# A change to a kernel

A Trainium2 kernel in Tile. Each change is traced through the code before it is run; then its result is given, and at the end why.

## The inputs

From the reference program:

~~~python
D_MODEL = 1024
BATCH = 1
SEQ = 1024
DEPTH = 1
HEAD_DIM = 64
W_FOX = (D_MODEL * 3 // 8) // HEAD_DIM * HEAD_DIM
N_HEADS_FOX = W_FOX // HEAD_DIM
CONV_CH = D_MODEL // 4
W_DIL = D_MODEL - W_FOX - CONV_CH
N_HEADS_DIL = W_DIL // HEAD_DIM
DILATION_PAIRS = ((128, 1), (512, 4), (2048, 16))
CONV_K = 31
FFN_CONV_K = 3
D_FF = ((8 * D_MODEL // 3 + 127) // 128) * 128
Q_BLOCK = 128
EPS = 1e-6
OFF_QA = 0
OFF_KA = OFF_QA + W_FOX
OFF_VA = OFF_KA + W_FOX
OFF_FA = OFF_VA + W_FOX
OFF_QB = OFF_FA + N_HEADS_FOX
OFF_KB = OFF_QB + W_DIL
OFF_VB = OFF_KB + W_DIL
OFF_GV = OFF_VB + W_DIL
OFF_GG = OFF_GV + CONV_CH
N_IN = OFF_GG + CONV_CH
kernel_name = 'hybrid_fox_dilated_conformer_convffn'
_first_inputs = setup_inputs
_narrow_inputs = setup_inputs
~~~

The reference program's inputs, by name, type and shape:

~~~text
x: float32 [1, 1024, 1024]
ln1_g: float32 [1, 1024]
w_in: float32 [1, 1024, 2822]
b_forget: float32 [1, 6]
g_out_fox: float32 [1, 384]
g_out_dil: float32 [1, 384]
conv_w: float32 [1, 31, 256]
conv_b: float32 [1, 256]
cnorm_g: float32 [1, 256]
cnorm_b: float32 [1, 256]
w_o: float32 [1, 1024, 1024]
ln2_g: float32 [1, 1024]
w_up: float32 [1, 1024, 5632]
ffn_conv_w: float32 [1, 3, 5632]
ffn_conv_b: float32 [1, 5632]
w_down: float32 [1, 2816, 1024]
g_final: float32 [1024]
~~~

## The kernel

This version passes the check below. Parts that the changes do not touch are left out, as marked.

~~~python
from itertools import chain
from contextlib import ExitStack, nullcontext
import concourse.bass as bass
import concourse.tile as tile
from concourse import mybir
from concourse._compat import with_exitstack
F32 = mybir.dt.float32
F32R = mybir.dt.float32r
BF16 = mybir.dt.bfloat16
AF = mybir.ActivationFunctionType
ALU = mybir.AluOpType
PSUM = bass.MemoryType.PSUM
P = 128
S = 1024
D = 1024
DT = D // P
NT = S // P
HALF = 512
NFOX = 6
NPAIR = 3
DFF = 2816
NFF = DFF // P
EPS = 1e-6
BIG = 1e30
WS = (2, 2, 0.6, 2, 0.6, 2, 0.6, 2)
WT = (1.4, 1.0, 1.8, 1.4, 1.4, 1.4, 2.2, 0.2)
TOTAL = sum(WS) + sum((n // 2 + 1) * w for n, w in enumerate(WT))
AHEAD = (3, 1, 1), 2
F1 = (9, 12, 14, 18, 21, 23, 27, 30)
F3 = (2, 4, 6, 14, 1, 6, 10)
FE = (0, 6, 6, 5)
ORD = (1, 6, 7, 5, 4, 2, 3)
UORD = (1, 6, 5, 3, 2, 7, 4)
PARTS = ((0, 1, 2), (3, 4, 5), (6, 7, 8))
NPR = sum(len(g) for g in PARTS)
LAST = 2 * NPR
NL = NFF - LAST
C_LN1, C_LN2, C_GF, C_GFOX, C_GDIL = 0, 8, 16, 24, 27
C_CB, C_CNG, C_CNB, C_CW = 30, 32, 34, 36
C_FW = C_CW + 62
C_FB = C_FW + 3 * 44
C_BF = C_FB + 44
N_PAR = C_BF + NFOX
@with_exitstack
def hybrid_trunk(ctx: ExitStack, tc: tile.TileContext, xT, par, win, wvf, wo, wup, wdn,
                 tri, ident, dtab, outT):
    nc = tc.nc
    V, A, G, T = nc.vector, nc.scalar, nc.gpsimd, nc.tensor
    cp = ctx.enter_context(tc.tile_pool(name="cp", bufs=1))
    wp = ctx.enter_context(tc.tile_pool(name="wp", bufs=4))
    ap_ = ctx.enter_context(tc.tile_pool(name="ap", bufs=16))
    dram = ctx.enter_context(tc.tile_pool(name="dram", bufs=1, space=bass.MemoryType.DRAM))
    A.preload_act_table_set("natural_log_exp_and_others")
    prm = cp.tile([P, N_PAR], F32, name="prm")
    onf = cp.tile([P, P], F32, name="onf")
    V.memset(onf, 1.0)
    epst = cp.tile([P, 1], F32, name="epst")
    V.memset(epst, EPS)
    def ln_exp_set():
        tc.keep_in_program_order(A.preload_act_table_set("natural_log_exp_and_others"))
    def col(c):
        return prm[:, c:c + 1]
    def act_tile(name, dt=F32R):
        return ap_.tile([P, S], dt, tag="act", name=name, bufs=16)
    def pair_tile(name, shape=None, dt=F32R):
        return ap_.tile(shape or [P, S], dt, tag="pair", name=name, bufs=8)
    def load_w(src, kt, name, hi_eng=None):
        with tc.high_priority():
            raw = wp.tile([P, 4, P], F32, tag="raw", name=f"raw_{name}", bufs=2)
            nc.sync.dma_start(raw[:, 0:kt, :], src)
            hi = wp.tile([P, 4, P], F32R, tag="wh", name=f"wh_{name}", bufs=3)
            lo = wp.tile([P, 4, P], F32R, tag="wl", name=f"wl_{name}", bufs=3)
# ... lines 73 to 80 left out
    def load_chunk(src, kt, name, **kw):
        w = []
        for k0 in range(0, kt, 4):
            n = min(4, kt - k0)
            w += load_w(src[:, k0:k0 + n, :], n, f"{name}_{k0}", **kw)
        return w
    def mm3(ps, w, x, sl, first, last, **kw):
        wh, wl = w
        xh, xl = x
        T.matmul(ps, lhsT=wh, rhs=xh[:, sl], start=first, stop=False, **kw)
        T.matmul(ps, lhsT=wh, rhs=xl[:, sl], start=False, stop=False, **kw)
        T.matmul(ps, lhsT=wl, rhs=xh[:, sl], start=False, stop=last, **kw)
    def mm_gen(ps, ws, xs, sl):
        n = len(ws)
        for i in range(n):
            mm3(ps, ws[i], xs[i], sl, i == 0, i == n - 1)
            yield
    def drain(gen):
        for _ in gen:
            pass
    def mm_all(ps, ws, xs, sl):
        drain(mm_gen(ps, ws, xs, sl))
    def colsum(ps, *srcs):
        for n, o in enumerate(srcs):
            T.matmul(ps, lhsT=onf, rhs=o, start=n == 0, stop=n == len(srcs) - 1)
    def rsqrt(out, ps, n_mean, v, t):
        A.activation(t, ps, AF.Ln, scale=1.0 / n_mean, bias=epst)
        V.tensor_scalar(v, ps, -0.5 / n_mean, -0.5 * EPS, op0=ALU.mult, op1=ALU.add)
        A.activation(out, t, AF.Exp, scale=-0.5)
        V.tensor_mul(t, out, out)
        V.tensor_mul(t, t, v)
        V.scalar_tensor_tensor(out, t, 1.5, out, op0=ALU.add, op1=ALU.mult)
    HS = [slice(0, HALF), slice(HALF, S)]
    xh_ = [[], []]
    def X(e, i, sl=slice(0, HALF)):
        return xh_[i][e // 2][:, e % 2, sl]
    YORD = (6, 7, 0, 1, 2, 3, 4, 5)
    with ExitStack() as cb_:
        bp = cb_.enter_context(tc.tile_pool(name="bp", bufs=1))
        g1c = bp.tile([P, DT], F32, name="g1c")
        A.dma_start(g1c, par[:, C_LN1:C_LN1 + DT])
        A.dma_start(prm, par)
        idf = bp.tile([P, P], F32, name="idf")
        A.dma_start(idf, ident)
        trf = bp.tile([P, P], F32, tag="tr", name="trf", bufs=1)
        A.dma_start(trf, tri)
        idb = [bp.tile([P, P], BF16, name=f"idb{r}") for r in range(2)]
        mkb = [bp.tile([P, P], BF16, name=f"mkb{r}") for r in range(2)]
        ps1 = cb_.enter_context(tc.tile_pool(name="ps1", bufs=2, space=PSUM))
        def sp_tile(name, shape=None, dt=F32):
            return bp.tile(shape or [P, S], dt, tag="sp", name=name, bufs=6)
        def y_tile(name):
            return bp.tile([P, S], F32, tag="y", name=name, bufs=4)
        def mm_ps(name):
            return ps1.tile([P, HALF], F32, tag="mm", name=name, bufs=2)
        def s_ps(name):
            return ps1.tile([P, HALF], F32, tag="sc", name=name, bufs=5)
        def pt_ps(name):
            return ps1.tile([P, HALF], F32, tag="sc", name=name, bufs=5)
        def half_rsqrt(out, ps, n_mean, name):
            v = bp.tile([P, HALF], F32, tag="ph", name=f"{name}v", bufs=2)
            t = bp.tile([P, HALF], F32, tag="pl", name=f"{name}t", bufs=2)
            rsqrt(out, ps, n_mean, v, t)
        order = (12, 14, 13, 15)
        xs = []
        acc = bp.tile([P, S], F32, tag="cbA", name="xacc", bufs=1)
# ... lines 147 to 149 left out
        for k in range(DT):
# ... lines 151 to 169 left out
            else:
                if k % 2 == 1:
                    sq = bp.tile([P, 2, S], F32, tag="VS", name=f"sq{k}", bufs=3)
                A.activation(sq[:, k % 2], xr, AF.Square)
                V.tensor_add(acc, acc, sq[:, k % 2])
        r1b = cp.tile([P, S], F32, tag="rb", name="r1b", bufs=1)
# ... lines 176 to 184 left out
        r1c = bp.tile([P, NT], F32, name="r1c")
# ... lines 186 to 197 left out
        def gates1():
            for dst, wi in ((us[1], 13), (gsg[1], 15)):
                w = load_chunk(win[wi], 8, f"w{wi}")
                for i in range(2):
                    ps = mm_ps(f"g{wi}_{i}")
                    drain(between(mm_gen(ps, w, xs, HS[i]), taps, 2))
                    V.tensor_mul(dst[:, HS[i]], ps, r1b[:, HS[i]])
        def gate_mul(c):
            A.activation(gsg[c], gsg[c], AF.Sigmoid)
            ln_exp_set()
            V.tensor_mul(us[c], us[c], gsg[c])
        def conv_taps(c):
            wc, u, y = C_CW + 31 * c, us[c], yc[c]
            V.tensor_scalar(y, u, col(wc + 30), col(C_CB + c), op0=ALU.mult, op1=ALU.add)
            yield
            for d in range(1, 31):
                V.scalar_tensor_tensor(y[:, d:], u[:, 0:S - d], col(wc + 30 - d), y[:, d:],
                                       op0=ALU.mult, op1=ALU.add)
                yield
        def between(gen, taps, every):
            for n, x in enumerate(gen):
                if n % every == every - 1:
                    next(taps, None)
                yield x
# ... lines 222 to 230 left out
        fg = bp.tile([P, NT, NFOX], F32, name="fg")
        VS = [bp.tile([P, NT, 4, 64], F32R, tag="VS", name=f"VS{p}", bufs=3) for p in range(NPAIR)]
        gate_mul(0)
        taps = conv_taps(0)
        for t in range(NT):
# ... lines 236 to 242 left out
            vf = bp.tile([P, 390], F32, tag="ev", name=f"vf{t}", bufs=2)
# ... lines 244 to 251 left out
        def proj_q(pr, out):
            QH, QL = pair_tile(f"QH{pr}"), pair_tile(f"QL{pr}")
            out["Q"] = (QH, QL)
            w = load_chunk(win[pr if pr < 3 else pr + 3], 8, f"wq{pr}")
            for i in range(2):
                ps = mm_ps(f"qps{pr}_{i}")
                yield from mm_gen(ps, w, xs, HS[i])
                qs = bp.tile([P, HALF], F32, tag="ev", name=f"qs{pr}_{i}", bufs=2)
                V.scalar_tensor_tensor(qs, ps, -0.125, r1b[:, HS[i]], op0=ALU.mult, op1=ALU.mult)
                h = HS[i]
                A.copy(QH[:, h], qs)
                G.tensor_sub(QL[:, h], qs, QH[:, h].bitcast(F32))
        def proj_k(pr, out):
            KH, KL = pair_tile(f"KH{pr}"), pair_tile(f"KL{pr}")
            out["K"] = (KH, KL)
            w = load_chunk(win[pr + 3 if pr < 3 else pr + 6], 8, f"wk{pr}")
            for i in range(2):
# ... lines 269 to 273 left out
                ks = bp.tile([P, HALF], F32, tag="ev", name=f"ks{pr}_{i}", bufs=2)
# ... lines 275 to 278 left out
        def proj_v(pr, out):
            VSp = bp.tile([P, NT, 4, 64], F32R, tag="VS", name=f"VS{pr}", bufs=3)
# ... lines 281 to 283 left out
            def turn_v(i, vs):
                tp = pt_ps(f"vtp{pr}_{i}")
                for j in range(4):
                    T.transpose(tp[:, P * j:P * j + P], vs[:, P * j:P * j + P], idf)
                src = tp.rearrange("p (t h d) -> p t h d", t=4, d=64)
                hi = VSp[:, 4 * i:4 * i + 4, 0::3, :]
                A.copy(hi, src)
                V.tensor_sub(VSp[:, 4 * i:4 * i + 4, 1:3, :], src, hi.bitcast(F32))
            for i in range(2):
                ps = mm_ps(f"vtps{pr}_{i}")
                yield from mm_gen(ps, w, xs, HS[i])
                vs = bp.tile([P, HALF], F32, tag="ev", name=f"vs{pr}_{i}", bufs=2)
# ... lines 296 to 300 left out
        def proj(pr, out):
            yield from proj_q(pr, out)
            if pr >= 3:
                yield from proj_v(pr, out)
            else:
                out["V"] = VS[pr]
            yield from proj_k(pr, out)
        def attention(pr, a, bias, fox, y, ahead):
# ... lines 309 to 311 left out
            den = [bp.tile([P, 8], F32, tag="den", name=f"den{pr}_{f}", bufs=3) for f in range(2)]
            def scores(qi):
                nk = P * (qi + 1)
                qsl = slice(P * qi, nk)
                heads = [(h, slice(64 * h, 64 * h + 64)) for h in range(2)]
                mn = [None, None]
                for h, _ in heads:
                    ws[qi, h] = sp_tile(f"w{pr}_{qi}_{h}")
                for c0 in range(0, nk, HALF):
                    m = min(HALF, nk - c0)
                    ks = slice(c0, c0 + m)
                    nm = f"{pr}_{qi}_{c0}"
                    ps = [s_ps(f"s{nm}_{h}") for h in range(2)]
                    diag = fox and c0 + m == nk
                    terms = ((QH, KH), (QL, KH), (QH, KL))
                    for n, (q, k) in enumerate(terms):
                        for h, ro in heads:
                            T.matmul(ps[h][:, 0:m], lhsT=q[ro, qsl], rhs=k[ro, ks],
                                     start=n == 0, stop=n == 2 and not diag)
                    if diag:
                        for r in range(2):
                            for h, ro in heads:
                                T.matmul(ps[h][:, m - P:m], lhsT=mkb[r][ro], rhs=idb[r][ro],
                                         start=False, stop=r == 1)
                    for h, _ in heads:
                        m2 = bp.tile([P, 1], F32, tag="mn", name=f"mn{nm}_{h}", bufs=8)
                        b = bias[h][:, ks] if fox else bias[h][:, S - nk + c0:S - nk + c0 + m]
                        V.tensor_tensor_reduce(out=ws[qi, h][:, ks], in0=ps[h][:, 0:m], in1=b, scale=1.0,
                                               scalar=3.0e38 if mn[h] is None else mn[h],
                                               op0=ALU.add, op1=ALU.min, accum_out=m2)
                        mn[h] = m2
                for h, _ in heads:
                    w = ws[qi, h]
                    A.activation(w[:, 0:nk], w[:, 0:nk], AF.Exp, scale=-1.0, bias=mn[h],
                                 accum_out=den[qi // 4][:, 4 * h + qi % 4:4 * h + qi % 4 + 1])
                yield WS[qi]
            def sums(f):
                V.reciprocal(den[f], den[f])
                tp = pt_ps(f"rdp{pr}_{f}")
                T.transpose(tp[0:8, 0:P], den[f], idf)
                row = bp.tile([8, P], F32, tag="tr", name=f"row{pr}_{f}", bufs=1)
                A.copy(row, tp[0:8, 0:P])
                nc.sync.dma_start(rdd[pr][f], row)
            def divide(i):
                r = bp.tile([P, 256], F32, tag="rdb", name=f"rdb{pr}_{i}", bufs=1)
                for h in range(2):
                    n = 4 * h + 2 * (i % 2)
                    src = rdd[pr][i // 2][n:n + 2].rearrange("(o a) s -> o (a s)", o=1)
                    nc.sync.dma_start(r[64 * h:64 * h + 64], src.broadcast_to([64, 256]))
                yi = y[:, 256 * i:256 * i + 256]
                return lambda: V.tensor_mul(yi, yi, r)
            def turn(i, h, m):
                nm = f"{pr}_{i}_{h}_{m}"
                blocks = [(2 * m, 0), (2 * m, 1), (2 * m + 1, 0), (2 * m + 1, 1)]
                if m == i:
                    blocks.pop(2)
                pt = pt_ps(f"pt{nm}")
                for b, (kt, j) in enumerate(blocks):
                    T.transpose(pt[:, P * b:P * b + P], ws[2 * i + j, h][:, P * kt:P * kt + P], idf)
                w = P * len(blocks)
                ph = bp.tile([P, HALF], F32R, tag="ph", name=f"ph{nm}", bufs=2)
                pl = bp.tile([P, HALF], F32R, tag="pl", name=f"pl{nm}", bufs=2)
                A.copy(ph[:, 0:w], pt[:, 0:w])
                V.tensor_sub(pl[:, 0:w], pt[:, 0:w], ph[:, 0:w].bitcast(F32))
                return ph, pl
            def values(i, h, m, av, phl):
                for kk in range(2):
                    kt = 2 * m + kk
                    vt = VSp[:, kt, 2 * h:2 * h + 2, :].rearrange("p f d -> p (f d)")
                    full = m < i or kk == 0
                    o = av[:, 0:256] if full else av[:, P:256]
                    r = slice(256 * kk, 256 * kk + 256 if full else 384)
                    T.matmul(o, lhsT=vt, rhs=phl[0][:, r], start=kt == 0, stop=False)
                    T.matmul(o, lhsT=vt, rhs=phl[1][:, r], start=False, stop=kt == 2 * i + 1)
            yield from scores(0)
            yield from scores(1)
            for i, h in steps:
                ro = slice(64 * h, 64 * h + 64)
                rx = slice(64 - 64 * h, 128 - 64 * h)
                if i < NT // 2 - 1 and pr >= 2:
                    yield from scores(2 * i + 2 + h)
                av = ps1.tile([P, 256], F32, tag="av", name=f"av{pr}_{i}_{h}", bufs=1)
                prev = None
                if (i % 2, h) == (1, 0):
                    sums(i // 2)
                if (i % 2, h) == (1, 1):
                    todo.append(divide(i - 1))
                for m in range(i + 1):
                    cur = turn(i, h, m)
                    yield WT[2 * i + h]
                    if (i, h, m) == AHEAD[0]:
                        yield from ahead()
                    if prev is not None:
                        values(i, h, m - 1, av, prev)
                    prev = cur
                if i < NT // 2 - 1 and pr < 2:
                    yield from scores(2 * i + 2 + h)
                values(i, h, i, av, prev)
                tmp = bp.tile([P, 256], F32, tag="yt", name=f"yt{pr}_{i}_{h}", bufs=1)
                with tc.high_priority():
                    A.copy(tmp[ro], av[rx])
                    V.tensor_add(y[ro, 256 * i:256 * i + 256], av[ro], tmp[ro])
                if (i % 2, h) == (1, 1):
                    todo.pop()()
                    divide(i)()
                    a.get("half", lambda i: None)(i // 2)
        def mix(main, fill, units):
            due = 0.0
            for weight in main:
                due += weight * units / TOTAL
                while due >= 1:
                    due -= 1
                    next(fill, None)
        at = {pr: {} for pr in range(6)}
        r2b_ = []
        def small(name):
            return bp.tile([P, NT * NFOX], F32, name=name)
# ... lines 429 to 431 left out
        V.tensor_tensor(ab, ab, fgv, op=ALU.min)
        A.activation(z, ab, AF.Exp)
        V.tensor_scalar(t2, z, 2.0, None, op0=ALU.add)
# ... lines 435 to 440 left out
        V.scalar_tensor_tensor(pl_, pl_, 1.0, z, op0=ALU.add, op1=ALU.mult)
        V.tensor_scalar(ab, fgv, 0.0, None, op0=ALU.min)
        V.scalar_tensor_tensor(ab, pl_, -2.0, ab, op0=ALU.mult, op1=ALU.add)
        def decay_sums():
# ... lines 445 to 456 left out
            ct = bp.tile([nn, P], F32, name="ct")
            V.tensor_copy(ct, ctp[0:nn, 0:P])
            cd = dram.tile([NT, NFOX, P], F32, name="cd")
            nc.sync.dma_start(cd.rearrange("t h s -> (t h) s"), ct)
            return cd
        def decay(h):
            t = cp.tile([P, S], F32, tag="rb2", name=f"cb{h}", bufs=1) if h % 2 else \
                bp.tile([P, S], F32, tag="cbA", name=f"cb{h}", bufs=1)
            src = st["cd"][:, h, :].rearrange("(o t) s -> o t s", o=1)
            nc.sync.dma_start(t.rearrange("p (t s) -> p t s", s=P), src.broadcast_to([P, NT, P]))
            return t
        def conv_norm(i):
            q, both = [], []
            def add():
                both.append(bp.tile([P, HALF], F32, tag="ev", name=f"cs{i}", bufs=2))
                G.tensor_add(both[0], yc[0][:, HS[i]], yc[1][:, HS[i]])
            def center():
                ps = pt_ps(f"cmu{i}")
                colsum(ps, both[0])
                for c in range(2):
                    V.scalar_tensor_tensor(yc[c][:, HS[i]], ps, -1.0 / 256, yc[c][:, HS[i]],
                                           op0=ALU.mult, op1=ALU.add)
            def squares():
                for c in range(2):
                    q.append(bp.tile([P, HALF], F32, tag="ph" if c else "pl", name=f"cq{i}{c}", bufs=2))
                    A.activation(q[c], yc[c][:, HS[i]], AF.Square)
                G.tensor_add(q[0], q[0], q[1])
            def scale():
                ps = pt_ps(f"cvar{i}")
                colsum(ps, q[0])
                rb = bp.tile([P, HALF], F32, tag="ev", name=f"crb{i}", bufs=2)
                half_rsqrt(rb, ps, 256, f"cr{i}")
                for c in range(2):
                    G.tensor_mul(yc[c][:, HS[i]], yc[c][:, HS[i]], rb)
                if i:
                    for c in range(2):
                        A.activation(yc[c], yc[c], AF.Silu, scale=col(C_CNG + c), bias=col(C_CNB + c))
                    ln_exp_set()
            return add, center, squares, scale
        def group_norm(ys, i, name):
            q = [bp.tile([P, HALF], F32, tag=("pl", "ph")[c % 2], name=f"{name}q{i}{c}", bufs=2)
# ... lines 498 to 504 left out
            rb = bp.tile([P, HALF], F32, tag="ev", name=f"{name}r{i}", bufs=2)
# ... lines 506 to 510 left out
        def split(dst, src, g=None, halves=(0, 1)):
            for i in halves:
                t = ap_.tile([P, 2, HALF], F32R, tag="act", name=f"y{dst}_{i}", bufs=16)
                yhl[dst][i] = t
                if g is None:
                    A.copy(t[:, 0], src[:, HS[i]])
                    G.tensor_sub(t[:, 1], src[:, HS[i]], t[:, 0].bitcast(F32))
                else:
                    A.activation(t[:, 0], src[:, HS[i]], AF.Identity, scale=col(g))
                    V.scalar_tensor_tensor(t[:, 1], src[:, HS[i]], col(g), t[:, 0].bitcast(F32),
                                           op0=ALU.mult, op1=ALU.subtract)
        def y_part(part, i):
            ts = [yhl[k][i] for k in YORD[4 * part:4 * part + 4]]
            return [(t[:, 0, :], t[:, 1, :]) for t in ts]
        def out(e, i, part):
            if part == 0:
                if e % 2 == 0:
                    xh_[i].append(pair_tile(f"x1_{i}_{e}", [P, 2, HALF], F32))
                nc.sync.dma_start(X(e, i), xT[e][:, HS[i]])
            w = load_w(wo[e][:, 4 * part:4 * part + 4], 4, f"wo{e}_{i}_{part}")
            ps = mm_ps(f"oc{e}_{i}_{part}")
            yield from mm_gen(ps, w, y_part(part, i), slice(0, HALF))
            V.tensor_add(X(e, i), ps, X(e, i))
        rdd = [[dram.tile([8, P], F32, name=f"rdd{pr}_{f}") for f in range(2)] for pr in range(6)]
        ycd = [dram.tile([P, S], F32, name=f"ycd{c}") for c in range(2)]
# ... lines 536 to 539 left out
        st = {}
        def after(gen, acts):
            for n, _ in enumerate(gen):
                yield
                if n in acts:
                    acts[n]()
        def fill1():
            at[2]["V"] = VS[2]
            steps = [*conv_norm(0), *conv_norm(1)]
            yield from after(chain(proj_q(2, at[2]), proj_k(2, at[2])), dict(zip(F1, steps)))
        def fill3():
            acc = cp.tile([P, S], F32, tag="rb2", name="rfacc", bufs=1)
            def squares(c, *hs):
                for h in hs:
                    q = acc[:, h] if c == 0 else bp.tile([P, HALF], F32, tag="ev", name=f"rfq{h.start}{c}", bufs=2)
                    A.activation(q, yf[c][:, h], AF.Square)
                    if c:
                        G.tensor_add(acc[:, h], acc[:, h], q)
            def norm(i):
                ps = pt_ps(f"rfps{i}")
                colsum(ps, acc[:, HS[i]])
                rb = bp.tile([P, HALF], F32, tag="ev", name=f"rf{i}", bufs=2)
                half_rsqrt(rb, ps, 384, f"rfr{i}")
                for c in range(3):
                    G.tensor_mul(yf[c][:, HS[i]], yf[c][:, HS[i]], rb)
# ... lines 565 to 570 left out
        def last_fill():
            for part in range(2):
                for e in range(DT):
                    yield from out(e, 0, part)
                    if part:
                        acc = r2b_[0][:, HS[0]]
                        q = bp.tile([P, HALF], F32, tag="ev", name=f"xq{e}", bufs=2) if e else acc
                        A.activation(q, X(e, 0), AF.Square)
                        if e:
                            V.tensor_add(acc, acc, q)
                    elif e == 0:
                        r2b_.append(cp.tile([P, S], F32, tag="rb", name="r2b", bufs=1))
# ... lines 583 to 586 left out
        def start(pr):
            fox = pr < 3
            y = cp.tile([P, S], F32, tag="rb2", name="y4", bufs=1) if pr == 4 else y_tile(f"y{pr}")
# ... lines 590 to 592 left out
            else:
                if pr == 3:
                    st["tab"] = bp.tile([P, S], F32, tag="cbA", name="dil_tab", bufs=1)
                    nc.sync.dma_start(st["tab"], dtab)
                bias = [st["tab"]] * 2
            def ahead():
                if pr < 5:
                    drain(fills[pr])
                    mains[pr + 1] = start(pr + 1)
                    for _ in range(AHEAD[1] if pr else 1):
                        yield next(mains[pr + 1])
# ... lines 604 to 606 left out
        def dil_half(i):
            group_norm(yd, i, "rd")
            for c in range(3):
                split(3 + c, yd[c], C_GDIL + c, [i])
        at[5]["half"] = dil_half
        for pr in range(6):
            mix(mains[pr] if pr else between(mains[pr], taps, 2), fills[pr], (30, 32, 49, 48, 48, 66)[pr])
# ... lines 614 to 635 left out
    fp = ctx.enter_context(tc.tile_pool(name="fp", bufs=1, reuse_waits="tile"))
    ps2 = ctx.enter_context(tc.tile_pool(name="ps2", bufs=8, space=PSUM, reuse_waits="tile"))
    def bank(name):
        return ps2.tile([P, HALF], F32, tag="up", name=name, bufs=8)
    def cb_tile(name, shape=None, dt=F32):
        return fp.tile(shape or [P, 2, HALF], dt, tag="cb", name=name, bufs=12)
    def x_tile(name):
        return fp.tile([P, 2, HALF], F32, tag="x", name=name, bufs=4)
    def ur_tile(name, shape=None):
        return fp.tile(shape or [P, S], F32, tag="ur", name=name, bufs=2)
    ring = []
    START = "RwwwwRw"
    def raw_tile(name, shape=None):
        ring.append(START[len(ring)] if len(ring) < len(START) else ring[-7])
        if ring[-1] == "R":
            return wp.tile(shape or [P, 4, P], F32, tag="raw", name=name, bufs=2)
        return fp.tile(shape or [P, 4, P], F32, tag="rw2", name=name, bufs=5)
    tb = [x_tile(f"tb{k}") for k in range(4)]
    sq2 = ur_tile("sq2", [P, 2, HALF])
    r2vt = cp.tile([P, 2, HALF], F32, tag="rb2", name="r2vt", bufs=1)
    comb = {}
    def half_pair(name, pool, dt=F32):
        if pool == "a":
            return ap_.tile([P, 2, HALF], dt, tag="act", name=name, bufs=16)
        return cb_tile(name, None, dt)
    def comb_split(b, k, src):
        t = comb[b, k] = half_pair(f"{b}_{k}", place[b, k], F32R)
        A.copy(t[:, 0, :], src)
        V.tensor_sub(t[:, 1, :], src, t[:, 0, :].bitcast(F32))
    def wsum(j, src=None, n=4):
        if src is None:
            src = {11: wup[j][:, 0:4], 12: wup[j][:, 4:8],
                   21: wup[NFF + j][:, 0:4], 22: wup[NFF + j][:, 4:8]}
        def tile_(name):
            return raw_tile(f"{name}_{j}")[:, 0:n]
        def block(b):
            t = tile_(f"a{b}")
            nc.sync.dma_start(t, src[b])
            return t
        with tc.high_priority():
            a11, a21, a22 = block(11), block(21), block(22)
            s1 = tile_("s1")
            V.tensor_add(s1, a21, a22)
            s2 = tile_("s2")
            V.tensor_sub(s2, s1, a11)
            V.tensor_sub(a21, a11, a21)
            a12 = block(12)
            s4 = tile_("s4")
            V.tensor_sub(s4, a12, s2)
        return {1: a11, 2: a12, 3: s4, 4: a22, 5: s1, 6: s2, 7: a21}
    PROD = {1: "b11", 2: "b21", 3: "b22", 4: "t4", 5: "t1", 6: "t2", 7: "t3"}
    FULL = slice(0, HALF)
    wcount = [0]
    def wsplit(j, n, t, nk=4, eng=G):
        with tc.high_priority():
            wcount[0] += 1
            pool, tag, b = (fp, "x", 1) if wcount[0] % 4 == 0 else (wp, "", 3)
            hi = pool.tile([P, 4, P], F32R, tag=f"{tag}wh", name=f"wh{j}_{n}", bufs=b)[:, 0:nk]
            lo = pool.tile([P, 4, P], F32R, tag=f"{tag}wl", name=f"wl{j}_{n}", bufs=b)[:, 0:nk]
            A.copy(hi, t)
            eng.tensor_sub(lo, t, hi.bitcast(F32))
        return [(hi[:, k, :], lo[:, k, :]) for k in range(nk)]
    def prod(ps, n, w, x=None, first=True, **kw):
        x = x or [comb[PROD[n], k] for k in range(4)]
        x = [(t[:, 0, :], t[:, 1, :]) for t in x]
        for k in range(len(w)):
            mm3(ps, w[k], x[k], FULL, first and k == 0, k == len(w) - 1, **kw)
    free = {"a": 0, "c": 0}
    place = {(b, k): "c" if b in ("t2", "t3", "t4") else "a" for b in PROD.values() for k in range(4)}
    def slot_tile(name, shape, dt=F32):
        pool = max(free, key=lambda p: free[p])
        assert free[pool] > 0
        free[pool] -= 1
        if pool == "a":
            return ap_.tile(shape, dt, tag="act", name=name, bufs=16), pool
        return cb_tile(name, shape, dt), pool
    td = [dram.tile([P, 7, HALF], F32, tag=f"td{p}", name=f"td{p}") for p in range(NPR)]
    hd = [dram.tile([P, S], F32, tag=f"hd{p}", name=f"hd{p}") for p in range(NL)]
    def up(j, then):
        ws = wsum(j)
        urg, urv = ur_tile(f"urg{j}"), ur_tile(f"urv{j}")
        sc = cp.tile([P, 2, HALF], F32, tag="rb2", name=f"sc{j}", bufs=1)
        u1, u2 = sc[:, 0, :], sc[:, 1, :]
        h0, h1, g0, g1 = urv[:, HS[0]], urv[:, HS[1]], urg[:, HS[0]], urg[:, HS[1]]
        M = {}
# ... lines 721 to 731 left out
        def evict():
            for n, (m, need, f) in enumerate(rules):
                if n not in done and m in M and done.issuperset(need):
                    f()
                    done.add(n)
# ... lines 737 to 744 left out
    cvs = {}
    def conv_first(j, ur, cc, v):
        wc = C_FW + 3 * (NFF * v + j)
        A.activation(cc, ur, AF.Identity, scale=col(wc + 2), bias=col(C_FB + NFF * v + j))
    def conv_tap(j, ur, cc, v, d):
        wc = C_FW + 3 * (NFF * v + j)
        V.scalar_tensor_tensor(cc[:, d:], ur[:, 0:S - d], col(wc + 2 - d), cc[:, d:],
                               op0=ALU.mult, op1=ALU.add)
    def cg_tile(j):
        return cp.tile([P, S], F32, tag="rb", name=f"cg{j}", bufs=1)
    def cv_tile(j):
        cvs[j] = x_tile(f"cv{j}")
        return cvs[j].rearrange("p i s -> p (i s)")
    def store(j):
        if j >= LAST:
            return [lambda: nc.sync.dma_start(hd[j - LAST], cvs[j].rearrange("p i s -> p (i s)"))]
        if j % 2 == 0:
            return []
        p, b1, b2 = j // 2, cvs.pop(j - 1), cvs.pop(j)
        b11, b12, b21, b22 = b1[:, 0], b1[:, 1], b2[:, 0], b2[:, 1]
        tiles = []
        def diffs():
            nc.sync.dma_start(td[p][:, 0, :], b11)
            nc.sync.dma_start(td[p][:, 5:7, :], b2)
            tiles.extend((x_tile(f"ta{p}"), x_tile(f"tb{p}")))
            ta, tb = tiles
            V.tensor_sub(ta[:, 1], b22, b12)
            V.tensor_sub(tb[:, 0], b12, b11)
        def sums():
            ta, tb = tiles
            V.tensor_add(ta[:, 0], ta[:, 1], b11)
            nc.sync.dma_start(td[p][:, 1:3, :], ta)
        def rest():
            ta, tb = tiles
            G.tensor_sub(tb[:, 1], ta[:, 0], b21)
            nc.sync.dma_start(td[p][:, 3:5, :], tb)
        return [diffs, sums, rest]
    def gate(j, urg, urv):
        cg, cv = cg_tile(j), cv_tile(j)
        for ur, cc, v in ((urg, cg, 0), (urv, cv, 1)):
            conv_first(j, ur, cc, v)
            for d in (1, 2):
                conv_tap(j, ur, cc, v, d)
        A.activation(cg, cg, AF.Silu)
        V.tensor_mul(cv, cv, cg)
        for f in store(j):
            f()
    SORD = (1, 4, 6, 7, 5, 2, 3)
    FIRST, FRONT = 4, 3
    NP = len(SORD)
    ur, gated, tail = {}, {}, {}
    def after(j, n, new=None):
        urg, urv = ur[j]
        if n == 0:
            gated[j] = (new or cg_tile)(j), cv_tile(j)
        cg, cv = gated[j]
        if n == 0:
            conv_first(j, urv, cv, 1)
            conv_tap(j, urv, cv, 1, 1)
        elif n == 1:
            conv_first(j, urg, cg, 0)
            conv_tap(j, urv, cv, 1, 2)
        elif n == 2:
            conv_tap(j, urg, cg, 0, 1)
        elif n == 3:
            conv_tap(j, urg, cg, 0, 2)
        elif n == 4:
            A.activation(cg, cg, AF.Silu)
            V.tensor_mul(cv, cv, cg)
            tail[j] = store(j)
    def pipeline(n_last):
        hl, M, raw = {}, {}, {}
        def load(j, b):
            src = {11: wup[j][:, 0:4], 12: wup[j][:, 4:8], 21: wup[NFF + j][:, 0:4], 22: wup[NFF + j][:, 4:8]}[b]
            raw[j, b] = raw_tile(f"a{b}_{j}")
            nc.sync.dma_start(raw[j, b], src)
# ... lines 821 to 833 left out
        SRC = {1: 11, 4: 22, 6: "s2", 7: 21, 5: "s1", 2: 12, 3: "s4"}
        def prep(g):
            j, n = FIRST + g // NP, SORD[g % NP]
            if j < n_last:
                hl[g] = wsplit(j, n, raw[j, SRC[n]], eng=G if (g - FRONT) % NP in (4, 5) else V)
        def evict(j, k):
            if k == 0:
                M[j, "u1"] = cp.tile([P, HALF], F32, tag="rb2", name=f"u1_{j}", bufs=1)
# ... lines 842 to 870 left out
        for j in range(FIRST, n_last):
            nxt = j + 1 < n_last
            for k, n in enumerate(SORD):
# ... lines 874 to 898 left out
                if k < 4:
                    after(j - 1, k + 1)
                if k >= 4 and tail.get(j - 1):
                    tail[j - 1].pop(0)()
                if k == 6:
                    after(j, 0)
                    if nxt:
                        wsums(j + 1, 4)
        evict(n_last - 1, 6)
        for n in range(1, 5):
            after(n_last - 1, n)
        for f in tail[n_last - 1]:
            f()
    hc = {}
    jobs = [(g, n, p) for g in range(len(PARTS)) for n in ORD for p in PARTS[g]]
    loaded = {}
    def feed():
        while jobs and sum(free.values()):
            g, n, p = jobs.pop(0)
            i = ORD.index(n)
            c = (i + 1) // 2
            if (p, c) not in loaded:
                t = loaded[p, c] = x_tile(f"tr{p}_{c}")
                if c:
                    nc.sync.dma_start(t, td[p][:, 2 * c - 1:2 * c + 1, :])
# ... lines 924 to 927 left out
            hc[p, n] = t, pool
            A.copy(t[:, 0, :], src)
            (V if (i + p) % 3 else G).tensor_sub(t[:, 1, :], src, t[:, 0, :].bitcast(F32))
    def release(n):
        for k in range(4):
            free[place[PROD[n], k]] += 1
        feed()
    HT = ((0, 0), (1, 0), (0, 1), (1, 1), (2, 0), (2, 1), (3, 0), (3, 1))
    slots = [("o", e, 0) for e in range(DT)] + [(j, i, q) for j, i in HT for q in range(4)]
    pro = pipeline(NFF - 1)
    LATE = [slots.index(s) for s in ((1, 0, 3), (3, 0, 2), (3, 0, 3))]
    raws, ws_, ps_, gone = {}, {}, {}, set()
    acc2 = r2b[:, HS[1]]
    g1 = [half_pair(f"g1_{k}", "c") for k in range(4)]
    b11, b21 = [[tb[k][:, r, :] for k in range(4)] for r in range(2)]
    b12, b22 = [[g1[k][:, r, :] for k in range(4)] for r in range(2)]
    def slot_load(s):
        j, i, q = slots[s]
        src = wo[i][:, 4:8] if j == "o" else wup[j + NFF * (q % 2)][:, 4 * (q // 2):4 * (q // 2) + 4]
        raws[s] = raw_tile(f"d{s}")
        nc.sync.dma_start(raws[s], src)
    def slot_prep(s):
        ws_[s] = wsplit("s", s, raws.pop(s), eng=G if s < 11 or s % 4 == 3 else V)
    def slot_mm(s):
        j, i, q = slots[s]
        w = ws_.pop(s)
        if j == "o":
            ps_[s] = bank(f"o{i}")
            prod(ps_[s], 0, w, x=y_last)
        elif i == 0:
            ps_[j, q] = bank(f"p{j}_{q}")
            prod(ps_[j, q], 1 if q < 2 else 2, w, skip_group_check=True)
        else:
            prod(ps_[j, q % 2], 5 if q < 2 else 3, w, first=False, skip_group_check=True)
    def slot_evict(s):
        j, i, q = slots[s]
        gone.add(s)
        if j == "o":
            x = X(i, 1)
            V.tensor_add(x, ps_[s], x)
            A.activation(acc2 if i == 0 else r2vt[:, 1] if i == DT - 1 else sq2[:, i % 2], x, AF.Square)
            return 1
        if q < 2:
            return 0
        if (i, q) == (0, 2):
            ur[j] = [cp.tile([P, S], F32, tag=t, name=f"ur{j}{t}", bufs=1) for t in ("rb2", "rb")] if j == 1 else                 [ur_tile(f"ur{j}_{c}") for c in range(2)]
        u = ur[j][q - 2][:, HS[i]]
        if i == 0:
            A.copy(u, ps_[j, q])
            V.tensor_add(u, ps_[j, q - 2], u)
            return 1
        A.copy(u, ps_[j, q - 2])
        return 0
    def scaled(dst, e, i):
        V.scalar_tensor_tensor(dst, X(e, i), col(C_LN2 + e), r2b[:, HS[i]], op0=ALU.mult, op1=ALU.mult)
    def jobs_():
        for r, b in enumerate((b11, b21)):
            for k in range(4):
                def f(r=r, b=b, k=k):
                    scaled(b[k], 4 * r + k, 0)
                    comb_split(("b11", "b21")[r], k, b[k])
                yield 0, 2, f
        def norm():
            ps = bank("r2ps1")
            colsum(ps, acc2, r2vt[:, 1, :])
            rsqrt(r2b[:, HS[1]], ps, D, r2vt[:, 0, :], r2vt[:, 1, :])
        yield 9, 4, norm
        for k in range(4):
            def f(k=k):
                scaled(b12[k], k, 1)
                V.tensor_sub(b12[k], b12[k], b11[k])
                comb_split("t1", k, b12[k])
            yield 0, 3, f
        for k in range(4):
            def f(k=k):
                scaled(b22[k], 4 + k, 1)
                comb_split("b22", k, b22[k])
            yield 0, 2, f
        yield LATE[0] + 1, 1, lambda: slot_evict(LATE[0])
        def combos(k):
            V.tensor_sub(b22[k], b22[k], b12[k])
            comb_split("t2", k, b22[k])
            yield 2
            V.tensor_sub(b11[k], b22[k], b11[k])
            comb_split("t3", k, b11[k])
            yield 2
            V.tensor_sub(b21[k], b22[k], b21[k])
            comb_split("t4", k, b21[k])
            yield 2
        def conv(j, new=None):
            for n in range(5):
                after(j, n, new)
                yield 2
        def stored(j):
            for f in tail[j]:
                f()
                yield 2
        def late():
            for s in LATE[1:]:
                slot_evict(s)
                yield 1
        def x_cg(j):
            return x_tile(f"cg{j}").rearrange("p i s -> p (i s)")
        for first, gen in ((0, combos(0)), (0, combos(1)), (21, conv(0, x_cg)), (0, combos(2)), (0, combos(3)),
                           (25, conv(1, x_cg)), (0, stored(1)), (32, conv(2)), (35, late()), (35, pro_steps())):
            while True:
                got = []
                def f(gen=gen, got=got):
                    got.append(next(gen, None))
                    return got[0]
                yield first, None, f
                if got[0] is None:
                    break
    def pro_steps():
        for n in range(5):
            next(pro)
            yield 1
    def spread():
        todo = jobs_()
        job = next(todo)
        for s in range(FRONT):
            slot_load(s)
        for s in range(FRONT):
            slot_prep(s)
            slot_load(s + FRONT)
        units = 0
        def work(units):
            nonlocal job
            while units > 0 and job and job[0] <= s:
                u = job[2]()
                units -= (job[1] if job[1] is not None else u) or 0
                job = next(todo, None)
            return units
        for s in range(len(slots)):
            units = min(units, 2) + 4
            if slots[s][0] == 3 and slots[s][1]:
                while LATE[-1] not in gone:
                    work(1)
            slot_mm(s)
            if s and s - 1 not in LATE:
                units -= slot_evict(s - 1)
            if 3 <= s < 2 + DT - 1:
                V.tensor_add(acc2, acc2, sq2[:, (s - 2) % 2])
                units -= 1
            n = s + FRONT
            if n < len(slots):
                slot_prep(n)
                units -= n >= 11 and n % 4 != 3
                if n + FRONT < len(slots):
                    slot_load(n + FRONT)
            else:
                units = work(99)
                assert job is None
                next(pro)
            units = work(units)
        assert job is None
        slot_evict(len(slots) - 1)
        after(FIRST - 1, 0)
        drain(pro)
    with tc.manual_schedule(engines={nc.vector.engine, nc.scalar.engine, nc.gpsimd.engine}):
        spread()
    ur_last = up(NFF - 1, release)
    us_ = [cp.tile([P, 2, HALF], F32, tag="rb2", name="u2_0", bufs=1)]
    for g, prs in enumerate(PARTS):
        nk = len(prs)
        k0 = 2 * prs[0]
        for m in range(4):
            ka, kb = slice(k0, k0 + nk), slice(k0 + nk, k0 + 2 * nk)
            ws = wsum(f"d{g}_{m}", {11: wdn[m][:, ka], 12: wdn[m][:, kb],
                                    21: wdn[m + 4][:, ka], 22: wdn[m + 4][:, kb]}, nk)
            if (g, m) == (0, 1):
                gate(NFF - 1, *ur_last)
                ln_exp_set()
                us_.append(ur_tile("u2_1", [P, 2, HALF]))
            u2 = us_[m // 2][:, m % 2, :]
            c11, c12, c21, c22 = [X(m + 4 * r, i) for r in range(2) for i in range(2)]
            for n in ORD:
                w = wsplit(f"d{g}_{m}", n, ws[n], nk)
                ps = bank(f"d{n}_{g}_{m}")
                prod(ps, n, w, x=[hc[p, n][0] for p in prs])
                with tc.high_priority():
                    if n == 1 and g == 0:
                        A.copy(u2, ps)
                    for c in {1: (c11, u2), 2: (c11,), 3: (c12,), 4: (), 5: (c12, c22), 6: (u2,), 7: (c21, c22)}[n]:
                        if (n, g) != (1, 0) or c is not u2:
                            V.tensor_add(c, ps, c)
                    if n == 4:
# ... lines 1115 to 1123 left out
    for j in range(NL):
        raw = x_tile(f"hr{j}").rearrange("p i s -> p (i s)")
        nc.sync.dma_start(raw, hd[j])
        hh, hl = (slot_tile(f"h{n}{j}", [P, S], F32R)[0] for n in "hl")
# ... lines 1128 to 1134 left out
        raw = raw_tile(f"rl{e}")[:, 0:NL]
# ... lines 1136 to 1139 left out
    QW, QN = 256, S // 256
    def half_of(q):
        c = QW * q % HALF
        return QW * q // HALF, slice(c, c + QW)
    def finish(q, fa, sq):
        qsl = slice(QW * q, QW * q + QW)
        hsl = half_of(q)
        ps = bank(f"fps{q}")
        colsum(ps[:, 0:QW], fa[:, 0, :], *sq)
        rf_ = fa[:, 1, :]
        rsqrt(rf_, ps[:, 0:QW], D, fa[:, 2, :], fa[:, 3, :])
        for g in range(2):
            o = slot_tile(f"fo{q}_{g}", [P, 4, QW])[0]
            for e4 in range(4):
                x_ = X(4 * g + e4, *hsl)
                if e4 < 3 - (g and q == QN - 1):
                    V.scalar_tensor_tensor(o[:, e4, :], x_, col(C_GF + 4 * g + e4), rf_,
                                           op0=ALU.mult, op1=ALU.mult)
                else:
                    G.tensor_mul(o[:, e4, :], x_, rf_)
            nc.sync.dma_start(outT[4 * g:4 * g + 4, :, qsl].rearrange("e p s -> p e s"), o)
    todo = None
# ... lines 1162 to 1190 left out
        todo = (q, fa, [sq] if q == QN - 1 else [])
    finish(*todo)
def kernel(x, ln1_g, w_in, b_forget, g_out_fox, g_out_dil, conv_w, conv_b, cnorm_g, cnorm_b,
# ... lines 1194 to 1197 left out
    def arr(a):
        return np.asarray(a, dtype=np.float32)
    def cols(v):
        return arr(v).reshape(-1, P).T
    def chunks(w):
        k, n = w.shape
        return np.ascontiguousarray(w.reshape(k // P, P, n // P, P).transpose(2, 1, 0, 3))
# ... lines 1205 to 1233 left out
    aps = {k: nc.dram_tensor(f"in_{k}", v.shape, F32, kind="ExternalInput").ap() for k, v in ins.items()}
    aps["outT"] = nc.dram_tensor("outT", (DT, P, S), F32, kind="ExternalOutput").ap()
# ... lines 1236 to 1240 left out
~~~

## The check

Each version is built for the chip and then run in the instruction-level simulator with its race detector on. The run must end, and the outputs must be finite and agree with the reference within bounds. A version can fail by a data race, a semaphore race, a deadlock, NaN or inf, wrong values, a read of memory that it has not written, or a refusal by the build. The simulator fills memory that was never written with NaN and refuses most reads of bytes that still belong to an earlier tile. Tile gives a tile its slot at its first write; tiles of one tag take their slots in the order in which the code first writes them, while other ready work may be reordered; a deadlock over slots is found when the kernel is built.

## Change 1, to the kernel above

~~~diff
--- before.py
+++ after.py
@@ -383,15 +383,26 @@
                     r = slice(256 * kk, 256 * kk + 256 if full else 384)
                     T.matmul(o, lhsT=vt, rhs=phl[0][:, r], start=kt == 0, stop=False)
                     T.matmul(o, lhsT=vt, rhs=phl[1][:, r], start=False, stop=kt == 2 * i + 1)
+            def finish(i, h, m, av, phl):
+                values(i, h, m, av, phl)
+                if m < i:
+                    return
+                ro = slice(64 * h, 64 * h + 64)
+                rx = slice(64 - 64 * h, 128 - 64 * h)
+                tmp = bp.tile([P, 256], F32, tag="yt", name=f"yt{pr}_{i}_{h}", bufs=1)
+                with tc.high_priority():
+                    A.copy(tmp[ro], av[rx])
+                    V.tensor_add(y[ro, 256 * i:256 * i + 256], av[ro], tmp[ro])
+                if (i % 2, h) == (1, 1):
+                    todo.pop()()
+                    divide(i)()
+                    a.get("half", lambda i: None)(i // 2)
             yield from scores(0)
             yield from scores(1)
+            prev = None
             for i, h in steps:
-                ro = slice(64 * h, 64 * h + 64)
-                rx = slice(64 - 64 * h, 128 - 64 * h)
                 if i < NT // 2 - 1 and pr >= 2:
                     yield from scores(2 * i + 2 + h)
-                av = ps1.tile([P, 256], F32, tag="av", name=f"av{pr}_{i}_{h}", bufs=1)
-                prev = None
                 if (i % 2, h) == (1, 0):
                     sums(i // 2)
                 if (i % 2, h) == (1, 1):
@@ -402,19 +413,13 @@
                     if (i, h, m) == AHEAD[0]:
                         yield from ahead()
                     if prev is not None:
-                        values(i, h, m - 1, av, prev)
-                    prev = cur
+                        finish(*prev)
+                    if m == h == 0:
+                        avs = ps1.tile([P, 2, 256], F32, tag="av", name=f"av{pr}_{i}", bufs=1)
+                    prev = i, h, m, avs[:, h], cur
                 if i < NT // 2 - 1 and pr < 2:
                     yield from scores(2 * i + 2 + h)
-                values(i, h, i, av, prev)
-                tmp = bp.tile([P, 256], F32, tag="yt", name=f"yt{pr}_{i}_{h}", bufs=1)
-                with tc.high_priority():
-                    A.copy(tmp[ro], av[rx])
-                    V.tensor_add(y[ro, 256 * i:256 * i + 256], av[ro], tmp[ro])
-                if (i % 2, h) == (1, 1):
-                    todo.pop()()
-                    divide(i)()
-                    a.get("half", lambda i: None)(i // 2)
+            finish(*prev)
         def mix(main, fill, units):
             due = 0.0
             for weight in main:
@@ -658,10 +663,18 @@
         if pool == "a":
             return ap_.tile([P, 2, HALF], dt, tag="act", name=name, bufs=16)
         return cb_tile(name, None, dt)
+    low = []
+    def comb_low():
+        if low:
+            low.pop()()
     def comb_split(b, k, src):
-        t = comb[b, k] = half_pair(f"{b}_{k}", place[b, k], F32R)
+        t = half_pair(f"{b}_{k}", place[b, k], F32R)
         A.copy(t[:, 0, :], src)
-        V.tensor_sub(t[:, 1, :], src, t[:, 0, :].bitcast(F32))
+        comb_low()
+        def f():
+            V.tensor_sub(t[:, 1, :], src, t[:, 0, :].bitcast(F32))
+            comb[b, k] = t
+        low.append(f)
     def wsum(j, src=None, n=4):
         if src is None:
             src = {11: wup[j][:, 0:4], 12: wup[j][:, 4:8],
@@ -947,7 +960,7 @@
         raws[s] = raw_tile(f"d{s}")
         nc.sync.dma_start(raws[s], src)
     def slot_prep(s):
-        ws_[s] = wsplit("s", s, raws.pop(s), eng=G if s < 11 or s % 4 == 3 else V)
+        ws_[s] = wsplit("s", s, raws.pop(s), eng=G if s < 11 else V)
     def slot_mm(s):
         j, i, q = slots[s]
         w = ws_.pop(s)
@@ -992,6 +1005,7 @@
             colsum(ps, acc2, r2vt[:, 1, :])
             rsqrt(r2b[:, HS[1]], ps, D, r2vt[:, 0, :], r2vt[:, 1, :])
         yield 9, 4, norm
+        yield 0, 1, comb_low
         for k in range(4):
             def f(k=k):
                 scaled(b12[k], k, 1)
@@ -1001,9 +1015,10 @@
         for k in range(4):
             def f(k=k):
                 scaled(b22[k], 4 + k, 1)
+                if k == 3:
+                    slot_evict(LATE[0])
                 comb_split("b22", k, b22[k])
-            yield 0, 2, f
-        yield LATE[0] + 1, 1, lambda: slot_evict(LATE[0])
+            yield 0 if k < 3 else LATE[0] + 1, 2, f
         def combos(k):
             V.tensor_sub(b22[k], b22[k], b12[k])
             comb_split("t2", k, b22[k])
@@ -1014,10 +1029,37 @@
             V.tensor_sub(b21[k], b22[k], b21[k])
             comb_split("t4", k, b21[k])
             yield 2
-        def conv(j, new=None):
-            for n in range(5):
-                after(j, n, new)
+        def conv_value(j):
+            gated[j] = [None, cv_tile(j)]
+            conv_first(j, ur[j][1], gated[j][1], 1)
+            yield 0
+            for d in (1, 2):
+                conv_tap(j, ur[j][1], gated[j][1], 1, d)
                 yield 2
+        def conv_gate(j):
+            cg = gated[j][0] = x_tile(f"cg{j}").rearrange("p i s -> p (i s)")
+            conv_first(j, ur[j][0], cg, 0)
+            yield 0
+            for d in (1, 2):
+                conv_tap(j, ur[j][0], cg, 0, d)
+                yield 2
+            A.activation(cg, cg, AF.Silu)
+            yield 0
+        def conv_end(j):
+            comb_low()
+            cg, cv = gated[j]
+            V.tensor_mul(cv, cv, cg)
+            tail[j] = store(j)
+            yield 2
+        def turns(*gens):
+            gens = list(gens)
+            while gens:
+                for g in list(gens):
+                    u = next(g, None)
+                    if u is None:
+                        gens.remove(g)
+                    else:
+                        yield u
         def stored(j):
             for f in tail[j]:
                 f()
@@ -1026,10 +1068,11 @@
             for s in LATE[1:]:
                 slot_evict(s)
                 yield 1
-        def x_cg(j):
-            return x_tile(f"cg{j}").rearrange("p i s -> p (i s)")
-        for first, gen in ((0, combos(0)), (0, combos(1)), (21, conv(0, x_cg)), (0, combos(2)), (0, combos(3)),
-                           (25, conv(1, x_cg)), (0, stored(1)), (32, conv(2)), (35, late()), (35, pro_steps())):
+        for first, gens in ((0, [combos(0)]), (0, [combos(1)]), (21, [conv_value(0), combos(2)]),
+                            (0, [conv_gate(0), combos(3)]), (24, [conv_value(1), conv_end(0)]),
+                            (24, [conv_gate(1)]), (25, [conv_end(1)]), (0, [stored(1)]), (32, [conv_value(2)]),
+                            (32, [conv_gate(2)]), (34, [conv_end(2)]), (35, [late()]), (35, [pro_steps()])):
+            gen = turns(*gens)
             while True:
                 got = []
                 def f(gen=gen, got=got):
@@ -1072,7 +1115,7 @@
             n = s + FRONT
             if n < len(slots):
                 slot_prep(n)
-                units -= n >= 11 and n % 4 != 3
+                units -= n >= 11
                 if n + FRONT < len(slots):
                     slot_load(n + FRONT)
             else:
~~~

### Trace

1. The hunks, in order.
- `finish` takes over the end of a head: `values`, the `yt` copy and add, both divides, `a["half"]`. It is called one `turn` later.
- `av` [P,256] becomes `avs` [P,2,256], tag "av", bufs=1, shared by both heads of one `i`.
- `comb_split` defers its low half and its `comb` entry through `low`.
- `slot_prep` gives n >= 11 wholly to V; the unit count follows.
- `comb_low` becomes a job after `norm`, and `slot_evict(LATE[0])` moves inside the b22 job k=3.
- `conv` is split into value, gate and end generators, interleaved by `turns`; `cg2` moves from tag "rb" to tag "x".

2. `avs`, lifetime. 2·256·4 = 2048 bytes is one bank, and [P,256] was padded to a bank, so mm 2 + sc 5 + av 1 = 8 still holds. The definition of `steps` is left out; the `divide(i - 1)` logic needs i ascending with h=0 before h=1. Trip (0,0): `prev` is None, `avs` is created, and `prev = 0,0,0,avs[:,0],cur`. Trip (0,1), m=0: `finish` closes head 0, then `prev` takes `avs[:,1]`. Trip (1,0), m=0: `finish` reads the old `avs`, and only then is a new one made. The last head closes at `finish(*prev)` after the loop. No old reader follows a new first write.

3. Does head 1's `start=kt == 0` damage head 0? The Trainium skill's PSUM page says first_mm clears written-bits over the whole bank and not the data. Head 0's last matmul is issued in `finish` before head 1's first; two TensorE accesses to one bank keep queue order, and matmuls complete in program order. Head 0's sums stay readable. ACT and V reading columns 0:256 while PE writes 256:512 would be a bank collision, but both halves are one tile, and Tile orders two engines on one bank within a tensor. Closed.

4. The delayed tail. `todo.append(divide(i - 1))` comes at the start of (1,1); the pop now comes in (2,0) after `turn(2,0,0)`. No other append lies between, since (2,0) and (2,1) append nothing. The "rdb" order remains divide(0), divide(1). For i=3, `ahead()` runs at (3,1,1) with divide(2) pending, as before. Both halves of `y` are added before each multiply.

5. `dil_half(0)` now runs with `cur`'s ph/pl alive. `group_norm` writes pl, ph, pl: its third tile may need the slot of `cur`'s pl, whose reader `values(2,0,0)` stands later in the code. Is that a cycle? That matmul needs `cur` and the new `avs`, which needs only the copy and add of the old one; neither waits for `group_norm`. Attention is not under manual scheduling, so the matmul can go ahead as ready work. No cycle in the printed lines (part of `group_norm` is left out).

6. Does `last_fill` reach `out(e, 0, 1)` before `yhl[3..5][0]` exist? Weights yielded before the new point (two scores were consumed by `ahead`): .6+1.4+2+1+.6+3.6+2+2.8+.6+1.4 = 16. Times 66/38.6 gives 27 fill steps. Part 0 takes 8·4 = 32, so part 1 starts later.

7. `low`: is a source overwritten before its low half runs? In `combos(k)`, t2's low (b22[k]) runs within t3's `comb_split`; t3's (b11[k]) within t4's; t4's (b21[k]) in the next t2 or in `conv_end(0)`. b22[3] waits while only b22[0] changes. Sources are intact.

8. `comb` keys before `slot_mm`; units by hand. Slots s=0..5 run b11 and b21, with b21_3 left in `low`. s=8 ends at 3. s=9: 2+4-1 = 5, norm 4, `comb_low` 1, giving 0; slot 10 then finds all of b21. t1_0..3 run at s=10..13, b22_0 at s=14 (which lands t1_3; slot 16 needs it), b22_1 at 15, b22_2 at 16. s=17: 4-1 = 3, b22_3 leaves 1, so `combos(0)` step 1 runs and lands b22_3. Slot 18 needs exactly that. It fits with the one unit left.

9. `slot_evict(15)` first writes `ur[1][1]`, tag "rb", r2b's slot. It follows `scaled(b22[3], 7, 1)`, the last printed read of r2b, and at s=17 precedes slot 21, which accumulates into `ps_[1, 1]`.

10. Slots under manual V/ACT/G order, tag "x" (4). cv0 takes tb[0], freed by t4_0's low in `combos(1)`. cg0 takes tb[1], freed at `combos(2)` step 1. cv1 takes tb[2], freed at `combos(3)` step 1. `conv_end(0)` frees tb[3] and cg0 before cg1. ta and tb follow cg1's release. cv2 and cg2 come after `stored(1)`. All are free-pool allocations behind earlier instructions. Tag "cb": t4_2 onward reuse g1[0..3]; t4_3's copy waits on the final read of g1[3], which precedes it.

11. Tag "ur" (2): ur[2] is first written by evict(26) at s=27, when conv_gate(0) may be unfinished. Units: s=21 conv_first and combos(2) step 1 (-1); s=22 value tap 1 (0); s=23 step 2, tap 2 (-1); s=24 step 3 (0); s=25 gate first, combos(3) step 1, gate tap 1 (-1); s=26 step 2 (0). So at evict(26) `ur[0][1]` is free and `ur[0][0]` is not; ur[2][0] takes the free slot from the pool. s=27 then has 4-1-1 = 2 and runs gate tap 2. evict(27) at s=28 finds `ur[0][0]` free. It is tight, but ordered.

12. Reads by conv: conv_value(1) at first=24 follows evict(23) inside s=24; conv_value(2) at 32 follows evict(31). Computed on: conv_value(1) starts at s=29, stored(1) ends at s=34, conv_value(2) runs at s=35. At s=36 the loop forces conv_gate(2), conv_end(2) and `late`; ur[3] then finds ur[2] released. Every job's first is <= 35, so `work(99)` at s=37 can empty the list. `tail[2]` is [] and `cvs[2]` stays for store(3). Zero yields are not taken as None.

13. Weighing: no fault was found. The riskiest new accesses are ur[2]'s first write, closed by conv_value's taps at s=22 and 23, and slot 18's read of b22_3, closed by the unit left at s=17. What remains open are the left-out parts of `steps`, `group_norm` and `pipeline`. The forecast is a pass.

Verdict before the run: it passes the check (chance of passing: 84 in 100).

### Result

The version passed the check. It also gave the right result on a Trainium2 chip.

## Why change 1 passed

A near version deadlocked:

~~~text
DeadlockException: Deadlock detected!
Tile a11_5_6793 (needed by I-6794, InstDMACopy from kernel.py::833) is waiting for a slot of tag 'raw' of pool 'wp' (bufs=2); all of that tag's slots are held by a11_4_6711, a22_4_6715.
Tile ta0_6660 (needed by I-6662, InstTensorTensor from kernel.py::784) is waiting for a slot of tag 'x' of pool 'fp' (bufs=4); all of that tag's slots are held by cg2_6656, cv0_6358, cv1_6547, cv2_6615.
If the tiles on a line above must be live at the same time, raise bufs= for their tag or give some of them another tag.
  line 1279, in kernel: with tile.TileContext(nc) as tc:
~~~

From that version to this one:

~~~diff
--- before.py
+++ after.py
@@ -1071,6 +1071,6 @@
         for first, gens in ((0, [combos(0)]), (0, [combos(1)]), (21, [conv_value(0), combos(2)]),
                             (0, [conv_gate(0), combos(3)]), (24, [conv_value(1), conv_end(0)]),
-                            (24, [conv_gate(1)]), (32, [conv_value(2), conv_end(1)]), (32, [conv_gate(2), stored(1)]),
-                            (0, [conv_end(2)]), (35, [late()]), (35, [pro_steps()])):
+                            (24, [conv_gate(1)]), (25, [conv_end(1)]), (0, [stored(1)]), (32, [conv_value(2)]),
+                            (32, [conv_gate(2)]), (34, [conv_end(2)]), (35, [late()]), (35, [pro_steps()])):
             gen = turns(*gens)
             while True:
~~~

Tag "x" has `bufs=4`, and under the manual schedule its easiest failure is the store of pair 0. `diffs` makes `ta0` and `tb0`. The first write, `V.tensor_sub(ta[:, 1], b22, b12)`, reads cv1 and cv0, and both are still read in later steps of `stored(1)`. So cv0, cv1, ta0 and tb0 need all four slots.

This version keeps them free with `(25, [conv_end(1)]), (0, [stored(1)]), (32, [conv_value(2)])`. `conv_end(1)` makes the last read of cg1, `stored(1)` runs to its end, and only then does `cv_tile(2)` take a slot, followed by cg2.

The near version opened `conv_value(2)` beside `conv_end(1)` and `conv_gate(2)` ahead of `stored(1)`. Its message shows the state: ta0_6660 waits while cg2_6656, cv0_6358, cv1_6547 and cv2_6615 hold every slot. cv0 and cv1 are released only by the store that is waiting. cg2 is released only by `conv_end(2)`, later in V's fixed order, and cv2 is kept for the store of j = 3. The wait of a11_5_6793 on tag "raw" is likely a consequence, being held up behind the stuck V work.

The slot count and order come from the code, and the message confirms the cycle.

The trace in hindsight. The recount gives the same numbers: 27 fill steps in step 6, 1 unit left after the b22 job k=3 at s=17, gate tap 2 at s=27, and `stored(1)` ending at s=34.

Step 10 decided it: "cv2 and cg2 come after stored(1)" is the order that the near version broke. Step 13 ranked two other accesses as the riskiest, although tag "x" is full at `diffs`.

Step 2 rested on the left-out order of `steps`, step 5 on part of `group_norm`, and step 6 on `last_fill` being pair 5's filler. The pass settles these for the build and the simulator, and the chip run gave the right result.

To carry over. When jobs are reordered or interleaved under a manual schedule, count the live tiles of each tag at every first write, and check that its slots are not all held by tiles whose last read stands behind that write.
